# A change to a kernel

A Trainium2 kernel in raw Bass. Each change is traced through the code before it is run; then its result is given, and at the end why.

## The inputs

From the reference program:

~~~python
D_MODEL = 1024
BATCH = 1
SEQ = 256
DEPTH = 2
EPS = 1e-5
HEAD_DIM = 64
SSD_HEADS = 8
SSD_WIDTH = SSD_HEADS * HEAD_DIM
SSD_GROUPS = 2
SSD_STATE = 128
SSD_CHUNK = 128
CONV_K = 4
XBC_WIDTH = SSD_WIDTH + 2 * SSD_GROUPS * SSD_STATE
MOBA_HEADS = 4
MOBA_WIDTH = MOBA_HEADS * HEAD_DIM
MOBA_BLOCK = 256
MOBA_TOPK = 3
MOBA_QBLOCK = 64
SWA_HEADS = 4
SWA_KV_HEADS = 2
SWA_WIDTH = SWA_HEADS * HEAD_DIM
SWA_KV_WIDTH = SWA_KV_HEADS * HEAD_DIM
SWA_WINDOW = 128
SWA_BLOCK = 128
MIX_WIDTH = SSD_WIDTH + MOBA_WIDTH + SWA_WIDTH
N_IN = SSD_WIDTH + XBC_WIDTH + SSD_HEADS + 3 * MOBA_WIDTH + SWA_WIDTH + 2 * SWA_KV_WIDTH
PEER_HEADS = 8
PEER_TOPK = 16
PEER_NKEYS = 128
PEER_EXPERTS = PEER_NKEYS * PEER_NKEYS
PEER_DKEY = 256
PEER_HALF = PEER_DKEY // 2
PEER_CHUNK = 128
NSA_HEADS = 8
NSA_HEAD_DIM = 64
NSA_KV_HEADS = 2
NSA_GROUP = NSA_HEADS // NSA_KV_HEADS
NSA_WIDTH = NSA_HEADS * NSA_HEAD_DIM
KV_WIDTH = NSA_KV_HEADS * NSA_HEAD_DIM
CMP_LEN = 32
CMP_STRIDE = 16
def setup_inputs(seed=0):
    out = dict(first_inputs(seed))
    for name, value in second_inputs(seed + 1).items():
        if name != "x":
            out[name + "_2"] = value
    return out
def setup_inputs(seed=0):
    import zlib
    import numpy as np
    out = dict(_drawn_inputs(seed))
    spreads = {}
    factors = {'norm2_g': 2.884,
     'conv_b': 4.935,
     'ssd_norm_g': 3.953,
     'moba_norm_g': 4.514,
     'swa_sinks': 3.444,
     'swa_norm_g': 4.372,
     'ffn1_pre_g_2': 2.911,
     'ffn1_post_g_2': 3.714,
     'nsa_out_g_2': 3.427,
     'ret_gn_g_2': 6.096,
     'mix_post_g_2': 3.098,
     'xa_pre_g_2': 3.483,
     'xa_post_g_2': 3.343,
     'ffn2_pre_g_2': 5.3,
     'ffn2_post_g_2': 7.359}
    for name, (base, spread) in spreads.items():
        noise = np.random.default_rng([zlib.crc32(name.encode()), seed]).standard_normal(out[name].shape)
        drawn = base * np.exp(spread * noise) if base else spread * noise
        out[name] = __import__('jax').numpy.asarray(drawn.astype(out[name].dtype))
    for name, factor in factors.items():
        out[name] = (out[name] * factor).astype(out[name].dtype)
    return out
~~~

## The kernel

This version passes the check below. Parts that the changes do not touch are left out, as marked.

~~~python
from contextlib import ExitStack
import concourse.bass as bass
import numpy as np
from concourse import mybir
F32 = mybir.dt.float32
F32R = mybir.dt.float32r
BF16 = mybir.dt.bfloat16
U32 = mybir.dt.uint32
ALU = mybir.AluOpType
ACT = mybir.ActivationFunctionType
AX = mybir.AxisListType
P = 128
# ... lines 13 to 89 left out
def plan_first(before=None):
# ... lines 91 to 100 left out
    p.parted("wout", 4)
# ... lines 102 to 135 left out
    p.fill("wout", 4, last=(2, 2, 3, 3))
# ... lines 137 to 285 left out
def two_mixers_and_peer_then_nsa_retention_memory(nc, a, out, gates_dram, mem_dram, ada_dram):
# ... lines 287 to 290 left out
    with ctx:
# ... lines 292 to 336 left out
        def part(plan, l, name, i, after=0):
# ... lines 338 to 600 left out
        def _(pe):
# ... lines 602 to 734 left out
            for l in range(DEPTH):
                k = at(firsts[l], 0)
                def late_sum(*tiles):
                    for j in tiles if l == 0 else ():
                        s = KC * j + KC
                        pe.wait_ge(S("late_used"), s)
                        pe.wait_ge(*k.free("late", j))
                        mm(k.bank("late", j), ones, late_sub(s - 1), start=True, stop=True)\
                            .then_inc(k.fill_sem("late", j), 1)
# ... lines 744 to 768 left out
                        .then_inc(k.fill_sem("seg", i), 1)
                for i in range(4):
                    parts_by_feature(k, 0, "xbc", i, src=hT1, fresh=(k, "hT", "upper1", l * 12))
                    if i % 2 == 1:
                        late_sum(i // 2)
                parts_by_token(k, 0, "wint", 0, 0, cols=392, src=hT1)
                late_sum(2)
                for i in range(2):
                    parts_by_feature(k, 0, "mq", i, src=hT1)
                seg(0)
                seg(1)
                parts_by_feature(k, 0, "sq", 0, src=hT1)
                pe.wait_ge(*k.emptied("mq", 0))
                pe.wait_ge(*k.emptied("mq", 1))
                for i in range(ATT_H):
                    q0 = HD * (i % 2)
                    scores(k, "mS", i, mqk[q0:q0 + HD, i // 2, :], mqk[q0:q0 + HD, 2 + i // 2, :])
                seg(2)
                seg(3)
                late_sum(3)
                parts_by_feature(k, 0, "sq", 1, src=hT1)
                pe.wait_ge(S("conv_silu"), l + 1)
                for t in range(TT):
                    pe.wait_ge(*k.free("xs", t))
                    for c in range(4):
                        m = nc.tensor.transpose(k.bank("xs", t)[:, c * P:(c + 1) * P],
                                                conv[:, c, t * P:(t + 1) * P], ident)
                    m.then_inc(k.fill_sem("xs", t), 1)
                for g_ in range(2):
                    pe.wait_ge(*k.free("cb", g_))
                    b = k.bank("cb", g_)
                    mm(b[:, 0:T], conv[:, 4 + g_, 0:P], conv[:, 6 + g_, :], start=True, stop=True,
                       skip_group_check=True)
                    mm(b[:, T:3 * P], conv[:, 4 + g_, P:T], conv[:, 6 + g_, P:T], start=True, stop=True,
                       skip_group_check=True).then_inc(k.fill_sem("cb", g_), 1)
                pe.wait_ge(*k.emptied("sq", 0))
                pe.wait_ge(*k.emptied("sq", 1))
                for i in range(ATT_H):
                    q0 = HD * (i % 2)
                    scores(k, "sS", i, sqk[q0:q0 + HD, i // 2, :], sqk[q0:q0 + HD, 2 + i // 2, :])
                seg(4)
                seg(5)
                parts_by_token(k, 0, "z", 0, 0, src=hT1)
                late_sum(4)
                pe.wait_ge(S("mexp"), l + 1)
                for i in range(ATT_H):
                    turn(k, "mPT", i, mP[:, i, :])
                seg(6)
                seg(7)
                pe.wait_ge(*k.free("mO"))
                pe.wait_ge(*k.emptied("wint", 0))
                pe.wait_ge(*k.emptied("wint", 1))
                for i in range(ATT_H):
                    pe.wait_ge(*k.emptied("mPT", i))
                    b = k.bank("mO")
                    m = three_blocks(b[:, i * HD:(i + 1) * HD], b[:, T + i * HD:T + (i + 1) * HD], mP[:, i, :],
                                     vt[:, 0, i * HD:(i + 1) * HD], vt[:, 1, i * HD:(i + 1) * HD])
                m.then_inc(k.fill_sem("mO"), 1)
                pe.wait_ge(S("sexp"), l + 1)
                for i in range(ATT_H):
                    turn(k, "sPT", i, sP[:, i, :])
                pe.wait_ge(*k.free("sO"))
                for i in range(ATT_H):
                    pe.wait_ge(*k.emptied("sPT", i))
                    b = k.bank("sO")
                    c = 256 + (i // 2) * HD
                    m = three_blocks(b[:, i * HD:(i + 1) * HD], b[:, T + i * HD:T + (i + 1) * HD], sP[:, i, :],
                                     vt[:, 0, c:c + HD], vt[:, 1, c:c + HD])
                m.then_inc(k.fill_sem("sO"), 1)
                pe.wait_ge(*k.free("y", 0))
                pe.wait_ge(*k.free("y", 1))
                for i in range(SSD_H):
                    pe.wait_ge(S("m_ssd"), l * SSD_H + (i + 1))
                    c = slice(i * HD, (i + 1) * HD)
                    three_blocks(k.bank("y", 0)[:, c], k.bank("y", 1)[:, c], Ldec[:, i, :],
                                 xdt[:, 0, c], xdt[:, 1, c])
                pe.drain().then_inc(k.fill_sem("y", 0), 1)
                pe.drain().then_inc(k.fill_sem("y", 1), 1)
                for i in range(4):
                    if i % 2 == 0:
# ... lines 849 to 855 stand in the diff
                    if i in (1, 4):
                        late_sum(6 + i // 4)
                for i in range(8):
                    pe.wait_ge(*k.emptied("wq", i))
                for i in range(8):
                    t, hp = i // 4, i % 4
                    pe.wait_ge(*k.free("s", i))
                    for j in range(4):
                        c = 4 * hp + j
                        key = colp[:, K1["k1" if j % 2 == 0 else "k2"]:][:, 0:P]
                        m = mm(k.bank("s", i)[:, j * P:(j + 1) * P], qT[:, c, t * P:(t + 1) * P], key,
                               start=True, stop=True, skip_group_check=True)
                    m.then_inc(k.fill_sem("s", i), 1)
                def first_layer(n, t, u):
                    pe.wait_ge(*k.free("U", u, t))
                    by_feature(expert_part(l, 0, n), k.bank("U", u), hT1)
                def ada_rows(n):
                    for tile in range(ADA_TILES if l + 1 < DEPTH else 0):
                        if ada_sub_step(KC * tile + KC - 1) + 2 == n:
                            pe.wait_ge(*k.free("row", 0, tile))
                            pe.wait_ge(S("ada_used"), KC * tile + KC)
                            mm(k.bank("row")[0:1, :], ones[:, 0:1], ada_acc[tile % 2], start=True, stop=True,
                               skip_group_check=True).then_inc(k.fill_sem("row"), 1)
                order = expert_order()
                for n in range(2 * CHOOSE):
                    first_layer(n, *order[n][1:])
                pe.wait_ge(S("chosen"), l + 1)
                for i in range(2):
                    pe.wait_ge(*k.free("eT", i))
                    for j in range(4 - 2 * i):
                        m = nc.tensor.transpose(k.bank("eT", i)[:, j * P:(j + 1) * P],
                                                E3[:, 2 * i + j // 2, (j % 2) * P:(j % 2 + 1) * P], ident)
                    m.then_inc(k.fill_sem("eT", i), 1)
                def gate_group(i):
                    pe.wait_ge(S("hot"), l * GROUPS + (i + 1))
                    for j in range(2):
                        pe.wait_ge(*k.free("G", j, i))
                        for t in range(4):
                            m = mm(k.bank("G", j)[:, t * P:(t + 1) * P], hotA[:, i % 2, 4 * j + t, :],
                                   hotB[:, i % 2, 4 * j + t, :], start=True, stop=True, skip_group_check=True)
                        m.then_inc(k.fill_sem("G", j), 1)
                for n in range(2 * CHOOSE, 2 * AHEAD):
                    first_layer(n, *order[n][1:])
                    if n < 2 * CHOOSE + GROUPS // 2:
                        for i in range(2):
                            gate_group(2 * (n - 2 * CHOOSE) + i)
                for i in range(4):
                    pe.wait_ge(*k.free("acc", i))
                    mm(k.bank("acc", i), zeros, cst[:, 0:NBLK], start=True, stop=False, skip_group_check=True)
                def second_layer(n, t, u):
                    p_ = expert_part(l, 0, n)
                    up, lo = halves_of(p_, 2)
                    def one_pass(src, w):
                        for c in range(2):
                            for t_ in range(TT):
                                for dh in range(2):
                                    m = mm(k.bank("acc", 2 * t_ + dh), src[:, u, c, t_ * P:(t_ + 1) * P],
                                           w[:, c, dh * NBLK:(dh + 1) * NBLK], start=False, stop=False,
                                           skip_group_check=True)
                        return m
                    pe.wait_ge(*p_.upper())
                    pe.wait_ge(S("gated"), l * (2 * TURNS) + t * 2 + (u + 1))
                    one_pass(hid_lo, up)
                    one_pass(hid_up, up).then_inc(upper_used, 1)
                    pe.wait_ge(*p_.lower())
                    one_pass(hid_up, lo).then_inc(parts_done, 1)
                for n in range(2 * AHEAD, EXPERTS):
                    layer, t, u = order[n]
                    (first_layer, second_layer)[layer](n, t, u)
                    ada_rows(n)
                for i in range(4):
                    mm(k.bank("acc", i)[:, 0:2], zeros, cst[:, 0:2], start=False, stop=True,
                       skip_group_check=True).then_inc(k.fill_sem("acc", i), 1)
            with pe.Fori(0, DEPTH) as l:
                k = at(second, l)
                def ffn(f, n):
                    scaled_transposes(k, f + "T", (l * 4 + n) * TT, busy=5 if n else 8)
                    for i in range(FC):
                        parts_by_feature(k, l, f + "gu", i, fresh=(k, f + "T", "upper_gain", (l * 4 + n) * 4))
                    for nb in range(2):
# ... lines 936 to 1100 left out
        def _(act):
# ... lines 1102 to 1165 left out
            for l in range(DEPTH):
# ... lines 1167 to 1177 left out
                    for j in tiles if l == 0 else ():
                        c = len(ADA_FRONT) + j
                        take(k, "late", j, mod[:, c * NBLK:(c + 1) * NBLK])
                if l == 0:
                    act.wait_ge(*k.slot_over(2))
                    act.wait_ge(*k.slot_over(3))
                    for n in range(2):
                        upper_part(part(firsts[0], 0, "xbc", n))
                else:
                    exp_a()
                def late_scaled(part_):
                    for s in range(3 * part_, min(3 * part_ + 3, ADA_LATE) if l == 0 else 0):
                        act.wait_ge(late_landed[s % LATE_BUFS], 16 * (s // LATE_BUFS) + 16)
                        f(late_sub(s), late_sub(s), ACT.Copy, scale=cT[:, s % KC:s % KC + 1])\
                            .then_inc(S("late_scaled"), 1)
                def ahead(name, first_, n=1):
                    for i in range(first_, first_ + n):
                        parts_ahead(firsts[l], 0, name, i, 1)
                        late_scaled(firsts[l].parts[name, i] + SPLIT)
                if l == 0:
                    for i in (1, 3):
                        take(k, "mT", i, mem_t[:, 2 * i:2 * i + 2, :])
                upper_tokens(k, "hT", "upper1")
                if l == 0:
                    for i in range(4):
                        act.wait_ge(*k.emptied("mT", i))
                    act.dma_start(mem_dram, mem_t[:, :, :].rearrange("p c t -> p (c t)")).then_inc(S("mem_kept"), 16)
                late_scaled(0)
                late_scaled(1)
                ahead("xbc", 0)
                act.wait_ge(S("mem_kept"), 16)
                act.wait_ge(S("xpad0"), l + 1)
                act.sem_inc(S("held"), 1)
                for i in range(4):
                    if i:
                        ahead("xbc", i)
                    take(k, "xbc", i, xpad[:, 2 * i:2 * i + 2, 3:259])
                    if i == 2:
                        late_take(0)
                if l == 0:
                    exp_a()
                ahead("wint", 0)
                late_take(1)
                ahead("wint", 1)
                act.wait_ge(S("sp_abs"), l + 1)
                f(stat(72, 16), stat(56, 16), ACT.Exp, scale=-1.0).then_inc(S("sp_exp"), 1)
                ahead("mq", 0)
                late_take(2)
                act.wait_ge(S("sp_one"), l + 1)
                f(stat(120, 16), stat(88, 16), ACT.Ln).then_inc(S("sp_log"), 1)
                ahead("mq", 1)
                take(k, "mq", 0, mqk[:, 0:2, :], scale=HD ** -0.5)
                take(k, "mq", 1, mqk[:, 2:4, :])
                act.wait_ge(S("conv"), l + 1)
                f(conv[:, :, :], conv[:, :, :], ACT.Silu).then_inc(S("conv_silu"), 1)
                def decays(i):
                    for j in (i, i + 1):
                        take(k, "seg", j, Ldec[:, j, :], ACT.Exp, src=k.bank("seg", j)[:, 0:384])
                decays(0)
                ahead("sq", 0)
                take(k, "sq", 0, sqk[:, 0:2, :], scale=HD ** -0.5)
                decays(2)
                late_take(3)
                ahead("sq", 1)
                take(k, "sq", 1, sqk[:, 2:4, :])
                softmax_exp([mP[:, i, :] for i in range(ATT_H)], ATT_H, 184, 192, "mmax", l + 1, "mexp")
                decays(4)
                softmax_exp([sP[:, i, :] for i in range(ATT_H)], ATT_H, 208, 216, "smax", l + 1, "sexp")
                f(stat(224, 8), stat(224, 8), ACT.Exp).then_inc(S("sink_exp"), 1)
                ahead("z", 0, 2)
                for t in range(TT):
                    take(k, "z", t, zs[:, t, :], ACT.Silu)
                late_take(4)
                for i in range(ATT_H):
                    take(k, "mPT", i, mP[:, i, :], src=k.bank("mPT", i)[:, 0:384])
                decays(6)
                for i in range(ATT_H):
                    take(k, "sPT", i, sP[:, i, :], src=k.bank("sPT", i)[:, 0:384])
                root("one", 2 * l + 1)
                upper_tokens(k, "yT", "upper1", (2, 3))
# ... lines 1258 to 1265 stand in the diff
                    deviation(t, t, EPS1_COL)
                upper_tokens(k, "h2T", "upper1")
                for i in range(1, 8, 2):
                    ahead("wq", i - 1, 2)
                    take(k, "wq", i, qT[:, 2 * i:2 * i + 2, :])
                    if i in (3, 5):
                        late_take(5 + i // 2)
                for n in range(SPLIT):
                    upper_part(expert_part(l, 0, n))
                for i in range(1, 8, 2):
                    take(k, "s", i, sc[:, 4 * i:4 * i + 4, :])
                def gelu(n, t, u):
                    act.wait_ge(*expert_part(l, 0, n).done())
                    if t >= AHEAD:
                        act.wait_ge(S("gated"), l * (2 * TURNS) + (2 * (t - AHEAD) + 2))
                    f(gact[t % AHEAD][:, u, :, :], k.bank("U", u), ACT.Gelu).then_inc(k.empty_sem("U", u), 1)
                def gates(i):
                    n = i // 2
                    act.wait_ge(gates_spilled[n % 2], l * (16 * GROUPS // 4) + (16 * (n // 2) + 16))
                    for j in range(2):
                        act.wait_ge(*k.filled("G", j, i))
                        f(gates_out[n % 2][:, :, 8 * (i % 2) + 4 * j:8 * (i % 2) + 4 * j + 4],
                          k.bank("G", j).rearrange("p (t i) -> p i t", t=4), ACT.Copy)\
                            .then_inc(k.empty_sem("G", j), 1)
                def ada_take(tile):
                    act.wait_ge(*k.filled("row", 0, tile))
                    act.sem_inc(S("held"), 1)
                    for b in range(2):
                        if tile:
                            act.wait_ge(ada_kept[b], 16 * tile)
                        m = f(ada_row[b], k.bank("row")[0:1, b * (NBLK // 2):(b + 1) * (NBLK // 2)], ACT.Copy)
                    m.then_inc(k.empty_sem("row"), 1)
                for n, (layer, t, u) in enumerate(expert_order()):
                    if n + SPLIT < EXPERTS:
                        upper_part(expert_part(l, 0, n + SPLIT))
                    elif l + 1 < DEPTH:
                        upper_part(part(firsts[l + 1], 0, "xbc", n + SPLIT - EXPERTS))
                    if l + 1 < DEPTH:
                        for tile in range(ADA_TILES):
                            if ada_sub_step(KC * tile + KC - 1) + 3 == n:
                                ada_take(tile)
                        if n == 2 * AHEAD + 4 * (TURNS - AHEAD):
                            mod_back(0, 2)
                        if n == 112:
                            act.wait_ge(S("gated"), 2 * (AHEAD + 3))
                            mod_back(2, 5)
                        if n == 118:
                            act.wait_ge(S("gated"), 2 * (AHEAD + 6))
                            row1_in(1)
                    if layer == 0:
                        gelu(n, t, u)
                    if n == 2 * CHOOSE - 5:
                        act.wait_ge(S("gmax"), l + 1)
                        f(gate, gate, ACT.Exp).then_inc(S("gexp"), 1)
                    if 0 <= n - 2 * CHOOSE < GROUPS // 2:
                        for i in range(2):
                            gates(2 * (n - 2 * CHOOSE) + i)
                    if n == 2 * AHEAD:
                        act.wait_ge(S("chosen"), l + 1)
                        if l + 1 < DEPTH:
                            col1_in(1)
                        else:
                            act.dma_start(final_g, a["final_g"].rearrange("(o n) -> o n", o=1).broadcast_to([P, D]))\
                                .then_inc(S("fin_in"), 16)
                            act.dma_start(colp[:, 0:K2["end"]], a["col2"][0]).then_inc(S("col_in"), 16)
                if l + 1 < DEPTH:
                    for t in range(TT):
                        act.wait_ge(S("x_peer"), l * TT + (t + 1))
                        square_sum(x[:, t, :], h[:, t, :], t)
                        deviation(t, t, EPS1_COL)
                    act.wait_ge(S("first_done"), l + 2)
                    mod_back(5, 6)
            act.wait_ge(S("fin_in"), 16)
            act.wait_ge(S("col_in"), 16)
            def rows(l, name, n, signal):
                act.dma_start(mod[:, R2[name]:R2[name] + n],
                              a["row2"][bass.ds(l, 1), R2[name]:R2[name] + n].broadcast_to([P, n]))\
                    .then_inc(S(signal), 16)
            for t in range(TT):
                act.wait_ge(S("x_peer"), (DEPTH - 1) * TT + (t + 1))
# ... lines 1346 to 1366 left out
                def ahead(name, first_, n=1):
                    parts_ahead(second, l, name, first_, n)
# ... lines 1369 to 1492 left out
        def _(v):
# ... lines 1494 to 1540 left out
            for l in range(DEPTH):
# ... lines 1542 to 1602 left out
                def ahead(name, first_, n=1):
                    parts_ahead(firsts[l], 0, name, first_, n)
# ... lines 1605 to 1755 left out
                ahead("wout", 0)
                lower_tokens(k, "yT", hT1[1], "upper1", l * 12 + 6, (0, 1))
                ahead("wout", 1)
# ... lines 1759 to 1763 left out
                for nb in range(2):
                    c = slice(nb * NBLK, (nb + 1) * NBLK)
                    for t in range(TT):
                        v.wait_ge(*k.filled("wout", 2 * nb + t))
                        v.tensor_tensor(tmpA[:, t, :], k.bank("wout", 2 * nb + t), mod[:, 2 * D:3 * D][:, c], ALU.mult)\
                            .then_inc(k.empty_sem("wout", 2 * nb + t), 1)
# ... lines 1770 to 1776 left out
                ahead("wout", 2)
                lower_tokens(k, "h2T", hT1[1], "upper1", l * 12 + 8)
                ahead("wout", 3)
# ... lines 1780 to 1937 left out
                def ahead(name, first_, n=1):
                    parts_ahead(second, l, name, first_, n)
# ... lines 1940 to 2336 left out
~~~

## The check

Each version is built for the chip and then run in the instruction-level simulator with its race detector on. The run must end, and the outputs must be finite and agree with the reference within bounds. A version can fail by a data race, a semaphore race, a deadlock, NaN or inf, wrong values, a read of memory that it has not written, or a refusal by the build. The simulator fills memory that was never written with NaN and refuses most reads of bytes that still belong to an earlier tile. The race detector takes semaphore waits and drains, with what follows from them, as order. Queue order serves between TensorE's matmuls and transposes, except in the row-tile case below; on another engine it does not order a compute instruction's write after an earlier compute instruction's read, whatever the distance. It also counts as data races, when nothing orders them, two engines on one PSUM bank and 32-partition quadrant, reads included; two matmuls from different row tiles of one tiling mode into one bank and quadrant; and two Pool instructions in which different Q7 cores both read or both write the same 16 partitions, the cores being counted from each operand's start partition. A wait on an engine's compute instruction covers its earlier compute instructions. Most reads of SBUF or PSUM bytes last written under another tensor's name are refused, padding included.

## Change 1, to the kernel above

~~~diff
--- before.py
+++ after.py
@@ -849,7 +849,8 @@
                         signal, banks = ("att_out", (2, 3)) if i == 0 else ("ssd_out", (0, 1))
                         transposes(k, "yT", h, signal, l * TT, banks=banks)
                     half_by_token(k, 0, "wout", i, src=hT1, fresh=(k, "yT", "upper1", l * 12 + 4, True))
-                late_sum(5)
+                    if i == 1:
+                        late_sum(5)
                 transposes(k, "h2T", h, "h2", l * TT, busy=4)
                 for i in range(8):
                     parts_by_feature(k, 0, "wq", i, src=hT1, fresh=(k, "h2T", "upper1", l * 12 + 8))
@@ -1258,8 +1259,9 @@
                 root("one", 2 * l + 2)
                 ahead("wout", 0)
                 upper_tokens(k, "yT", "upper1", (0, 1))
-                ahead("wout", 1, 3)
+                ahead("wout", 1, 2)
                 late_take(5)
+                ahead("wout", 3)
                 for t in range(TT):
                     act.wait_ge(S("x_mixed"), l * TT + (t + 1))
                     square_sum(x[:, t, :], h[:, t, :], t)
~~~

### Trace

1. Hunk by hunk. On the `pe` queue, `late_sum(5)` moves from after the four-trip `wout` loop to the end of trip `i == 1`. It touches the bank of `late` 5, `late_used`, and that tile's free and fill semaphores. On the `act` queue, `ahead("wout", 1, 3)` splits into `ahead("wout", 1, 2)` and `ahead("wout", 3)`, with `late_take(5)` between them. It touches the same `late` bank, a slice of `mod`, and the converted weight parts. No shape or operand changes.

2. What does `late_sum(5)` wait for? At `l == 0` the lines are `s = KC * j + KC` and `pe.wait_ge(S("late_used"), s)`. With D_MODEL 1024 and P 128, KC is 8, so s = 48. It then reads `late_sub(47)`. All of late steps 0 to 47 must have been used. The engine that raises `late_used` is in lines left out, but a step cannot count as used before its scaled operand exists: `f(late_sub(s), late_sub(s), ACT.Copy, ...)` increments `late_scaled` for each s.

3. Where does `act` scale steps 45 to 47? `late_scaled(part_)` covers `range(3 * part_, min(3 * part_ + 3, ADA_LATE))`, so they belong to part_ = 15. The calls are `late_scaled(0)`, `late_scaled(1)`, then inside `ahead`, `late_scaled(firsts[l].parts[name, i] + SPLIT)`. Two explicit calls before `ahead("xbc", 0)` cover steps 0 to 5. For steps 6 to 8 to follow without a gap, part 0 must call `late_scaled(2)`, so SPLIT is 2.

4. Part numbers, from the order of `ahead` calls: xbc 0..3 are 0..3, wint 4 and 5, mq 6 and 7, sq 8 and 9, z 10 and 11, wout 12..15, wq 16..23. Some trips:
   - `ahead("xbc", 0)` scales 6..8.
   - `ahead("z", 0, 2)` scales 36..38 and 39..41. That covers step 39 for `late_sum(4)`, and `late_take(4)` indeed follows it.
   - `ahead("wout", 0)` calls `late_scaled(14)`, steps 42..44.
   - `ahead("wout", 1)` calls `late_scaled(15)`, steps 45..47.
   
   The numbering fits the placement of the other takes: tile 3 needs step 31, in part_ 10, which is `ahead("sq", 0)`, just before `late_take(3)`. So tile 5 becomes available only through `ahead("wout", 1)`.

5. What stands before `ahead("wout", 1, 2)` on `act`? The order is `ahead("wout", 0)`, then `upper_tokens(k, "yT", "upper1", (0, 1))`, then `ahead("wout", 1, 2)`. The `upper_tokens` call takes the `yT` banks 0 and 1 out of PSUM, so it must wait for TensorE to fill them. Its body is left out; reading those banks without the fill would be a race in the passing version. The Trainium skill's PSUM page says ScalarE's queue is strict FIFO, so the later scaling cannot pass this wait.

6. Who fills `yT` 0 and 1? On `pe`: `signal, banks = ("att_out", (2, 3)) if i == 0 else ("ssd_out", (0, 1))`, then `transposes(k, "yT", h, signal, l * TT, banks=banks)` under `if i % 2 == 0`. Trip 0 fills banks 2 and 3; trip 2 fills banks 0 and 1. Trips 1 and 3 transpose nothing.

7. Does the new order close a cycle? Layer 0, by hand:
   - `pe` trip 0 transposes (2, 3) and runs `wout` 0. Trip 1 runs `wout` 1, then waits for `late_used >= 48`.
   - `act` passes `upper_tokens(..., (2, 3))`, runs `ahead("wout", 0)` with steps up to 44, and waits for `yT` 0 and 1.
   - Those banks come from `pe` trip 2, behind the wait for 48.
   - The 48 needs steps 45..47, which `act` issues only behind its `yT` wait.
   
   At most 45 late steps can have been used. In the old order trip 2 ran before `late_sum(5)`, so `act` was released. The cycle is closed.

8. Does some other engine rescue it? Printed `late_scaled` work is on `act` alone, and `yT` 0 and 1 are transposed only by `pe`. VectorE's `lower_tokens(k, "yT", ..., (0, 1))` needs the same banks, so it also stops.

9. Remaining places. The bank of `late` 5 is set in plan lines left out; its free wait could add another block, but that is not needed for the finding. Once reached, the `act` move itself would be harmless: `late_take(5)` follows the scaling of 45..47, and `ahead("wout", 3)` does not feed `late_sum(5)`. At `l == 1` both late helpers are empty.

10. Forecast: TensorE waits for late steps that ScalarE cannot scale until TensorE transposes `yT` 0 and 1. This holds on every schedule of layer 0 and precedes any output, so a deadlock is expected first.

Verdict before the run: it deadlocks (chance of passing: 4 in 100).

### Result

The version deadlocked.

~~~text
DeadlockException: Deadlock detected!
simulate(): machine quiescent with 9 timeline(s) still parked — deadlock:
  Core 0: ACT waits for PE, PE waits for PL, PL waits for ACT.
  The program has branches, so an instruction said to be still to come may never run.
  Core 0: ACT is stuck at I-22306 (Activation, kernel.py:1136): bank5_filled (Sem105) is 4 and must be >= 5. PE I-3556 (Matmult, kernel.py:742) would add 1, but comes 1 instruction after I-3555, where PE is stuck; 22 more instructions would add to it.
  Core 0: PE is stuck at I-3555 (EventSemaphore, just before kernel.py:742): late_used (Sem151) is 45 and must be >= 48. PL I-2471 (TensorTensor, kernel.py:590) would add 1, but comes 1 instruction after I-2470, where PL is stuck; 18 more instructions would add to it.
  Core 0: PL is stuck at I-2470 (Drain, just before kernel.py:590): late_scaled (Sem161) is 45 and must be >= 46. ACT I-22314 (Activation, kernel.py:1192) would add 1, but comes 4 instructions after I-22306, where ACT is stuck; 18 more instructions would add to it.
  Core 0: DVE is stuck at I-26338 (TensorTensor, kernel.py:1533): upper1 (Sem168) is 6 and must be >= 7. ACT I-22306 (Activation, kernel.py:1136) would add 1, but ACT is stuck at it; 17 more instructions would add to it.
  Core 0: SP is stuck at I-282 (EventSemaphore, just before kernel.py:494
~~~

## Trying a fix

Step 7 found this cycle. ScalarE waits for `bank5_filled` 5 (now 4); TensorE for `late_used` 48 (now 45); Pool for `late_scaled` 46 (now 45). The SP line is cut. `late_sum(5)` must follow trip 2's transposes; trip 2's end still keeps it earlier than originally.

~~~diff
--- before.py
+++ after.py
@@ -850,5 +850,5 @@
                         transposes(k, "yT", h, signal, l * TT, banks=banks)
                     half_by_token(k, 0, "wout", i, src=hT1, fresh=(k, "yT", "upper1", l * 12 + 4, True))
-                    if i == 1:
+                    if i == 2:
                         late_sum(5)
                 transposes(k, "h2T", h, "h2", l * TT, busy=4)
~~~

Trip 2 fills yT 0 and 1 before TensorE waits for 48, so ScalarE can scale steps 45 to 47 and Pool can use them. Bank 5 likely keeps its old order, yT then late 5, because the open wout banks are other ones. The risk is a left-out load or Pool step that needs trip 3 first; the earlier sums follow the same pattern, so this is unlikely. ScalarE's moved take then follows a reachable fill. Chance of passing: 88 in 100.

The patched version passed the check.

The run confirms that, with `if i == 2:`, the wait for 48 can be met and that the split `ahead` calls around `late_take(5)` pass beside it; the patched version was not run on a chip. This cures the fault. It gives up placing the sum ahead of trip 2, so only trip 3 of `wout` still follows it. The forecast's bank order and its view of the left-out loads and Pool steps were guesses, which the run fits but does not show one by one. The printed lines show no other place to mend.

## Why change 1 failed

The rule comes from the code: each queue runs in order, so a wait must not stand ahead of an instruction that its own fulfilment needs. Before the change `late_sum(5)` stood after all four `wout` trips, hence behind the transposes of trip 2. A chip should hang too: these are real semaphore waits, and the Trainium skill's PSUM page gives strict FIFO for ScalarE and GpSimdE and program order for TensorE's matmuls.

The trace in hindsight. Steps 6 and 7 decided it, and they hold. The message adds that Pool is the engine that raises `late_used`, which step 2 left open. SPLIT = 2 and the part numbers in steps 3 and 4 were inferred from lines left out; the count of 45 scaled steps agrees with them. Step 5 rested on the unseen body of `upper_tokens`; ScalarE's wait on `bank5_filled` supports it. On step 9's doubt the message gives a part: the next PE instruction that would add to `bank5_filled` is the matmul at kernel.py:742, which is the one in `late_sum`, so `late` 5 lies in the bank whose `yT` fill ScalarE awaits. TensorE stopped at `late_used` first, so whether the free wait would also have blocked after trip 1 is not shown. After trip 2 that wait is met, since the patched version passes.

To carry over. When a wait is moved earlier on one engine's queue, list what the awaited engines must finish first, and check that none of it needs an instruction that now stands behind the wait.
